# A change to a kernel

A Trainium2 kernel in raw Bass. Each change is traced through the code before it is run; then its result is given, and at the end why.

## The inputs

From the reference program:

~~~python
D_MODEL = 1024
BATCH = 1
SEQ = 128
DEPTH = 1
DEC_BATCH = 1
DEC_SEQ = 256
PAST_LEN = 128
GRID_W = 64
EPS = 1e-6
GLA_HEADS = 4
GLA_DK = 64
GLA_DV = 128
GLA_GATE_RANK = 16
GLA_GATE_NORM = 16.0
GLA_CHUNK = 32
GLA_KEY_W = GLA_HEADS * GLA_DK
GLA_VAL_W = GLA_HEADS * GLA_DV
MLA_HEADS = 4
Q_LORA = 256
KV_LORA = 128
NOPE_DIM = 64
ROPE_DIM = 32
V_DIM = 128
QK_DIM = NOPE_DIM + ROPE_DIM
MLA_OUT_W = MLA_HEADS * V_DIM
ROPE_THETA = 10000.0
ATTN_BLOCK = 128
MIX_W = GLA_VAL_W + MLA_OUT_W
IN_WIDTHS = (GLA_KEY_W, GLA_KEY_W, GLA_VAL_W, GLA_VAL_W, GLA_GATE_RANK, GLA_GATE_RANK, Q_LORA, KV_LORA, ROPE_DIM)
D_IN = sum(IN_WIDTHS)
N_EXPERTS = 64
TOP_K = 8
N_GROUPS = 8
TOPK_GROUPS = 4
D_EXPERT = 256
ROUTED_SCALE = 2.5
MOE_BLOCK = 128
kernel_name = 'hybrid_gla_mla_moe_diffusion_step'
~~~

The reference program's inputs, by name, type and shape:

~~~text
x_prompt: float32 [1, 128, 1024]
x_sample: float32 [1, 256, 1024]
c: float32 [1, 1024]
state_gla_fwd: float32 [1, 1, 4, 64, 128]
state_gla_bwd: float32 [1, 1, 4, 64, 128]
cache_mla_ckv: float32 [1, 1, 128, 128]
cache_mla_krope: float32 [1, 1, 128, 32]
c_ctx: float32 [1024]
w_ada: float32 [1, 1024, 6144]
b_ada: float32 [1, 6144]
g_norm1: float32 [1, 1024]
g_norm2: float32 [1, 1024]
w_in: float32 [1, 1024, 1984]
w_gk_fwd: float32 [1, 16, 256]
b_gk_fwd: float32 [1, 256]
w_gk_bwd: float32 [1, 16, 256]
b_gk_bwd: float32 [1, 256]
g_gla_out: float32 [1, 128]
g_q_lora: float32 [1, 256]
w_uq: float32 [1, 256, 384]
g_kv_lora: float32 [1, 128]
w_ukv: float32 [1, 128, 768]
g_qk_q: float32 [1, 96]
g_qk_k: float32 [1, 96]
w_out: float32 [1, 1024, 1024]
w_router: float32 [1, 1024, 64]
b_router: float32 [1, 64]
w_exp_gate: float32 [1, 64, 1024, 256]
w_exp_up: float32 [1, 64, 1024, 256]
w_exp_down: float32 [1, 64, 256, 1024]
w_sh_gate: float32 [1, 1024, 256]
w_sh_up: float32 [1, 1024, 256]
w_sh_down: float32 [1, 256, 1024]
~~~

## The kernel

This version passes the check below. Parts that the changes do not touch are left out, as marked.

~~~python
from contextlib import ExitStack
import numpy as np
import concourse.bass as bass
from concourse import mybir
F32 = mybir.dt.float32
F32R = mybir.dt.float32r
BF16 = mybir.dt.bfloat16
I32 = mybir.dt.int32
ALU = mybir.AluOpType
ACT = mybir.ActivationFunctionType
AX = mybir.AxisListType
P = 128
D = 1024
NC = D // P
NT = 3
TOK = NT * P
EPS = 1e-6
GH, GDK, GDV = 4, 64, 128
MH, NOPE, ROPE, VD = 4, 64, 32, 128
QK = NOPE + ROPE
QL, KL = 256, 128
NE, NG, TOPG, TOPK, DE = 64, 8, 4, 8, 256
# ... lines 23 to 26 left out
SLOT = 64
JG = 4
NOVER = 48
NJ = NE + NOVER
def shape_constants():
    i = np.arange(P)
    ident = np.eye(P, dtype=np.float32)
    before = (i[:, None] <= i[None, :]).astype(np.float32)
    after = (i[:, None] >= i[None, :]).astype(np.float32)
    strict = (i[:, None] < i[None, :]).astype(np.float32)
    half = ROPE // 4
# ... lines 38 to 46 left out
    over = np.broadcast_to(np.arange(NOVER).astype(np.float32), (P, NOVER))
# ... lines 48 to 54 left out
for _n, _w in (("ident", P), ("before", P), ("after", P), ("strict", P), ("cos", 2 * ROPE), ("sin", 2 * ROPE),
               ("slot", JG * SLOT), ("earlier", NG * NG), ("over", NOVER), ("index", 1), ("sel", 2 * P), ("ones", P)):
# ... lines 57 to 59 left out
RW = {}
_o = 0
for _n, _w in (("g_gla_out", GDV), ("g_q_lora", QL), ("g_kv_lora", KL), ("g_qk_q", QK), ("g_qk_k", QK), ("b_router", NE)):
# ... lines 63 to 69 stand in the diff
def build(nc, A, O, stop=None):
    ctx = ExitStack()
    with ctx:
        base = (nc.sbuf_base + 63) // 64 * 64
        def at(name, off, shape, dt=F32):
            return nc.alloc_sbuf_tensor_at(name, shape, dt, offset=base + int(off * KB))
        def sem(name):
            return ctx.enter_context(nc.semaphore(name))
        keep = at("keep", 0, [P, 3 * P + JG * SLOT])
# ... lines 79 to 126 left out
        ident, strict, ones = (keep[:, k * P:(k + 1) * P] for k in range(3))
# ... lines 128 to 133 left out
        def tc(n):
            return tconst[:, TCW[n][0]:TCW[n][0] + TCW[n][1]]
# ... lines 136 to 164 left out
        sso, vo, ro, to = sm(NT, MH), sm(NT, MH), sm(NT, MH), sm(NT, MH)
# ... lines 166 to 170 left out
        ps = ctx.enter_context(nc.psum_tensor("ps", [P, 8, 512], F32))
# ... lines 172 to 176 left out
        S = {n: sem(n) for n in names}
# ... lines 178 to 187 left out
        h2T = at("h2T", 46, [P, NC, TOK])
        h2h = at("h2h", 10, [P, NT, NC, P], F32R)
        h2l = at("h2l", 22, [P, NT, NC, P], F32R)
        w_shgu = at("w_shgu", 156, [P, 2, NC, DE])
        w_shd = at("w_shd", 172, [P, 2, D])
        sh_sil = at("sh_sil", 180, [P, DE])
        sh_a = [at(f"sh_a{t}", 181 + t, [P, DE]) for t in range(NT)]
        sh_aT = at("sh_aT", 185.25, [P, 2, P])
# ... lines 196 to 202 stand in the diff
        identb = at("identb", 9.625, [P, P], BF16)
        raw_gu = [at(f"raw_gu{k}", 62 + 16 * k, [P, 2, NC, DE]) for k in range(2)]
# ... lines 205 to 219 stand in the diff
        gt2 = at("gt2", 170, [P, 2, D])
        x1_dram = nc.dram_tensor("x1_spill", [P, NT, D], F32, kind="Internal").ap()
        gt2_dram = nc.dram_tensor("gt2_spill", [2, D], F32, kind="Internal").ap()
        rt_used = [0]
        def rtile(*shape):
            n = int(np.prod(shape))
            a = rt[:, rt_used[0]:rt_used[0] + n]
            rt_used[0] += n
            assert rt_used[0] <= 3500
            if len(shape) == 2:
                a = a.rearrange("p (a b) -> p a b", b=shape[1])
            if len(shape) == 3:
                a = a.rearrange("p (a b c) -> p a b c", b=shape[1], c=shape[2])
            return a
        score, select, weight, picked = (rtile(NT, NE) for _ in range(4))
        top2 = rtile(NT * NG, 8)
        gscore, grank, gmask = rtile(NT, NG), rtile(NT, NG), rtile(NT, NG)
        gcmp, gcmp2 = rtile(NT, NG, NG), rtile(NT, NG, NG)
        top8 = rtile(NT, 8)
        wsum = rtile(NT)
        posp, poscount = rtile(NT, NE), rtile(NT, NE)
        cnt, nov, start, end = rtile(1), rtile(1), rtile(1), rtile(1)
        thr, cmpc = rtile(5), rtile(5)
        owner, owner2, offs = rtile(NOVER), rtile(NOVER), rtile(NOVER)
# ... lines 244 to 250 stand in the diff
        names2 = ("x1_in w_router_in shgu_in shd_in g2_in mod_rows gt2_out x1_out bc_ready mixT_sb x1_ready sq_done "
# ... lines 252 to 258 stand in the diff
        raw_dn_in = [sem(f"raw_dn_in{k}") for k in range(2)]
        block = ctx.enter_context(nc.Block())
        lat = [(0, 0), (1, 1), (1, 2)]
# ... lines 262 to 282 left out
        def _(sp):
# ... lines 284 to 334 left out
            def load_gu(slot, e):
                sp.dma_start(raw_gu[slot][:, 0], gate_of(e)).then_inc(raw_gu_in[slot], 16)
                sp.dma_start(raw_gu[slot][:, 1], up_of(e)).then_inc(raw_gu_in[slot], 16)
# ... lines 338 to 341 left out
            def load_dn(slot, e):
                sp.dma_start(raw_dn[slot][:], A["w_exp_down"][0, e].rearrange("(p c) n -> p c n", c=2)).then_inc(raw_dn_in[slot], 16)
# ... lines 344 to 346 left out
            sp.dma_start(w_shgu[:, 0], rows_pc(A["w_sh_gate"][0], DE)).then_inc(S["shgu_in"], 16)
            sp.dma_start(w_shgu[:, 1], rows_pc(A["w_sh_up"][0], DE)).then_inc(S["shgu_in"], 16)
            sp.dma_start(w_shd[:], A["w_sh_down"][0].rearrange("(p c) n -> p c n", c=2)).then_inc(S["shd_in"], 16)
            for t in range(NT):
                sp.wait_ge(S["x1_ready"], t + 1)
                sp.dma_start(x1_dram[:, t], x1[:, t]).then_inc(S["x1_out"], 16)
# ... lines 353 to 355 left out
            load_gu(1, 1)
            def group_loads(g, expert):
                for kind, j in SPLITS:
                    if kind == "gu":
                        sp.wait_ge(S["lo_gu_dve"], 2 * JG * g + 2 * j)
                        sp.wait_ge(S["lo_gu_pool"], 2 * JG * g + 2 * j)
                        load_gu(j % 2, expert(j))
                    else:
# ... lines 364 to 385 stand in the diff
            for s in range(2):
                sp.dma_start(gt2[:, s], gt2_dram[s:s + 1].partition_broadcast(P)).then_inc(S["tail_in"], 16)
            for t in range(NT):
# ... lines 389 to 394 left out
        def _(pe):
            def mm(out, l, r, first, last):
                return nc.tensor.matmul(out, l, r, start=first, stop=last)
# ... lines 398 to 470 left out
            for k in range(4):
                o = open_misc(f"z{k}")
                mm(o[:, 0:TOK], wgk[:, k // 2, k % 2, :], lrT[:], True, True).then_inc(S["misc_done"], 1)
# ... lines 474 to 519 left out
            def scores(t):
                for h in range(MH):
                    o = open_proj(f"s{t}{h}")
                    mm(o[:, 0:TOK], qryT[:, h, t * P:(t + 1) * P], keyT[:, h, P:], True, True).then_inc(S["proj_done"], 1)
# ... lines 524 to 688 left out
            mm(o[0:NE, 0:1], strict[0:NE, 0:NE], nov[0:NE], True, True).then_inc(S["misc_done"], 1)
# ... lines 690 to 697 left out
            mm(o[:, 0:NOVER], ones[0:NE], offs[0:NE], True, True)
            mm(o[:, NOVER:2 * NOVER], tc("index")[0:NE].to_broadcast([NE, P]), owner[0:NE], True, True)
            mm(o[:, 2 * NOVER:2 * NOVER + 1], ones[0:NE], nov[0:NE], True, True).then_inc(S["misc_done"], 1)
            pe.wait_ge(S["misc_sb"], misc_no["tabG"] + 1)
            o = open_misc("tabJ")
            for k, z in enumerate((poT, gaT)):
# ... lines 704 to 716 stand in the diff
                    for t in range(NT):
                        last = mm(ps[:, 6 + c % 2, z * 256:(z + 1) * 256], h[:, t, c, :], pick[:, t, :], t == 0, t == NT - 1)
                last.then_inc(S["gather_done"], 1)
            def gate_slots(g, col):
                pe.wait_ge(S["pickb_ready"], g + 2)
                pe.wait_ge(S["b5_sb"], 5 * g + 5)
                for j in range(JG):
                    for t in range(NT):
                        last = mm(ps[0:SLOT, 5, j * 4:j * 4 + 3], pickb[:, t, j, :], gparts[:, t, col + j, :] if isinstance(col, int)
                                  else gparts[:, t, bass.ds(col + j, 1), :].rearrange("p a b -> p (a b)"), t == 0, t == NT - 1)
                last.then_inc(S["place_mm"], 1)
            def place_slots(g, j):
                pe.wait_ge(S["b5_sb"], 5 * g + 1 + j)
                for t in range(NT):
                    for half in range(2):
                        last = mm(ps[half * SLOT:(half + 1) * SLOT, 5, t * P:(t + 1) * P], pickb[:, t, j, :], identb[:], True, True)
                last.then_inc(S["place_mm"], 1)
            def up(g, j, units):
# ... lines 735 to 748 stand in the diff
            def turn(g, j):
# ... lines 750 to 756 stand in the diff
                for f in range(2):
# ... lines 758 to 781 stand in the diff
            for t in range(NT):
                shared_down(t)
            pe.wait_ge(S["h2s_ready"], 1)
            pe.wait_ge(S["misc_sb"], len(misc))
# ... lines 786 to 792 stand in the diff
                if c >= 2:
                    pe.wait_ge(S["xs_act" if c % 2 == 0 else "xs_dve"], c // 2)
                for z, h in enumerate((h2h, h2l)):
                    for t in range(NT):
                        last = mm(ps[:, 6 + c % 2, z * 256:(z + 1) * 256], h[:, t, c, :], pick[:, t, :], t == 0, t == NT - 1)
                last.then_inc(S["gather_done"], 1)
            pe.wait_ge(S["pickb_ready"], 1)
            for j in range(JG):
# ... lines 801 to 833 stand in the diff
            def own(i):
                chain[0] += 1
                i.then_inc(S["act_chain"], 1)
                act.wait_ge(S["act_chain"], chain[0])
# ... lines 838 to 843 left out
            def take(n, out, w=512, rowsn=P, scale=None):
                act.wait_ge(S["proj_done"], proj_no[n] + 1)
                i = pbank(n, w)[0:rowsn]
                if scale is None:
                    nc.scalar.copy(out, i).then_inc(S["proj_sb"], 1)
# ... lines 849 to 856 left out
            act.sem_inc(S["rn_ln"], 1)
            root(v1, t1, r1)
            for c in range(NC):
                act.wait_ge(S["xT_done"], c + 1)
                nc.scalar.copy(hT[:, c, :], ps[:, 4 + c % 4, 0:TOK]).then_inc(S["xT_sb"], 1)
# ... lines 862 to 868 left out
            act.sem_inc(S["rn_ln"], 1)
# ... lines 870 to 894 left out
            act.sem_inc(S["proj_sb"], 1)
            for t in (1, 2):
                if t == 2:
                    act.wait_ge(S["misc_done"], misc_no["p1T3"] + 1)
                for h in range(MH):
# ... lines 900 to 904 left out
                    act.sem_inc(S["proj_sb"], 1)
# ... lines 906 to 926 left out
            def scores_take(t):
# ... lines 928 to 930 left out
                act.sem_inc(S["proj_sb"], 1)
# ... lines 932 to 942 left out
            for t in range(NT):
                nc.scalar.copy(h2h[:, t], h2[:, t].rearrange("p (j c) -> p c j", c=NC)).then_inc(S["h2h_ready"], 1)
            for t in range(NT):
# ... lines 946 to 948 left out
                nc.scalar.activation(sh_sil[:], mbank(f"sg{t}")[:, 0:DE], ACT.Silu).then_inc(S["sh_sil_ready"], 1)
            def high_gu(g, j, u):
                if u == 0:
                    act.wait_ge(raw_gu_in[j % 2], 32 * (2 * g + j // 2 + 1))
                act.wait_ge(S["gu_used"], 4 * (JG * g + j) + u + 1)
                nc.scalar.copy(wh[u][:].rearrange("p (m c) -> p m c", m=2),
                               raw_gu[j % 2][:, :, 2 * u:2 * u + 2, :].rearrange("p m c n -> p m (c n)"))\
                    .then_inc(S["hi_gu"], 1)
            def high_dn(g, j):
                act.wait_ge(raw_dn_in[j % 2], 16 * (2 * g + j // 2 + 1))
                act.wait_ge(S["dn_used"], 2 * (JG * g + j) + 3)
                nc.scalar.copy(wh[4][:], raw_dn[j % 2][:, 0]).then_inc(S["hi_d4"], 1)
# ... lines 961 to 1029 stand in the diff
            chain = [0]
            def own(i):
                chain[0] += 1
                i.then_inc(S["dve_chain"], 1)
                dve.wait_ge(S["dve_chain"], chain[0])
# ... lines 1035 to 1048 left out
            def ada(n=1):
                for _ in range(n):
# ... lines 1051 to 1055 left out
                    V.tensor_tensor(m, m, ps[0:2, 4, 0:256], ALU.add).then_inc(S["ada2_sb"], 1)
# ... lines 1057 to 1062 left out
            V.tensor_scalar(v1, ss1, 1.0 / D, EPS, ALU.mult, ALU.add).then_inc(S["rn_in"], 1)
# ... lines 1064 to 1068 left out
            V.tensor_copy(mod1[:].rearrange("p (n m) -> p n m", m=512), ps[0:2, 0:4, :]).then_inc(S["mod1_sb"], 1)
# ... lines 1070 to 1082 left out
            V.tensor_scalar(v2[:, 1, :], ss2[:, 1, :], 1.0 / KL, EPS, ALU.mult, ALU.add).then_inc(S["rn_in"], 1)
# ... lines 1084 to 1139 left out
            def qk_norm(z, n, ss, v, t, r, gain, first):
# ... lines 1141 to 1144 left out
                V.tensor_scalar(v, ss, 1.0 / QK, EPS, ALU.mult, ALU.add).then_inc(S["rn_in"], 1)
# ... lines 1146 to 1164 left out
            dve.sem_inc(S["key_ready"], 1)
            ada()
            qk_norm(qry, NT, ssq, vq, tq, rq, gqs[:], False)
            dve.sem_inc(S["qry_ready"], 1)
# ... lines 1169 to 1264 left out
            V.tensor_scalar(vo, sso, 1.0 / GDV, EPS, ALU.mult, ALU.add).then_inc(S["rn_in"], 1)
# ... lines 1266 to 1284 left out
            def norm2(t):
# ... lines 1286 to 1288 left out
                V.tensor_scalar(v3[:, t:t + 1], ss3[:, t:t + 1], 1.0 / D, EPS, ALU.mult, ALU.add).then_inc(S["rn_in"], 1)
                root(v3[:, t:t + 1], t3[:, t:t + 1], r)
                own(V.scalar_tensor_tensor(h2[:, t], x1[:, t], r, mul2[:, s], ALU.mult, ALU.mult))
                V.tensor_tensor(h2[:, t], h2[:, t], add2[:, s], ALU.add).then_inc(S["h2_ready"], 1)
# ... lines 1293 to 1340 left out
            def shared_act(t):
# ... lines 1342 to 1345 left out
                dve.sem_inc(S["sh_a_ready"], 1)
# ... lines 1347 to 1352 left out
            own(V.tensor_scalar(thr[0:NE], tc("over")[0:NE, 1:6], float(SLOT), None, ALU.mult))
            dve.wait_ge(S["misc_sb"], misc_no["cnt"] + 1)
            own(V.tensor_scalar(cmpc[0:NE], thr[0:NE], cnt[0:NE], None, ALU.is_lt))
            V.tensor_reduce(nov[0:NE], cmpc[0:NE], AX.X, ALU.add).then_inc(S["cnt_sb"], 1)
# ... lines 1357 to 1363 left out
            own(V.tensor_scalar(owner2[0:NE], ov, end[0:NE], None, ALU.is_lt))
            own(V.tensor_tensor(owner[0:NE], owner[0:NE], owner2[0:NE], ALU.mult))
            own(V.tensor_scalar(offs[0:NE], ov, start[0:NE], 1.0, ALU.subtract, ALU.add))
            V.scalar_tensor_tensor(offs[0:NE], offs[0:NE], float(SLOT), owner[0:NE], ALU.mult, ALU.mult).then_inc(S["owner_ready"], 1)
            shared_act(2)
            i = take("tabP")
            freed(V.tensor_copy(poT[0:NE].rearrange("p t j -> p (t j)"), i[0:NE, 0:TOK]))
            i = take("tabG")
# ... lines 1372 to 1383 stand in the diff
            own(V.tensor_scalar(posj[:, :, 0:NE], posp, -1.0, None, ALU.add))
            own(V.scalar_tensor_tensor(posj[:, :, NE:NJ], i[:, 0:NT * NOVER].rearrange("p (t j) -> p t j", t=NT), -1.0,
                                       offrow.unsqueeze(1).to_broadcast([P, NT, NOVER]), ALU.add, ALU.subtract))
            V.memset(posj[:, :, NJ:], -1.0)
            V.tensor_copy(gjob[:, :, 0:NE], weight)
            V.memset(gjob[:, :, NJ:], 0.0)
            freed(V.tensor_copy(gjob[:, :, NE:NJ], i[:, NT * NOVER:2 * NT * NOVER].rearrange("p (t j) -> p t j", t=NT)))
# ... lines 1391 to 1396 left out
            dve.sem_inc(S["jobs_ready"], 1)
            dve.wait_ge(S["h2s_ready"], 1)
            for t in range(NT):
# ... lines 1400 to 1403 left out
                for n in range(2):
                    i = take(f"sd{t}{n}")
                    freed(V.tensor_copy(acc[:, t, n * 512:(n + 1) * 512], i))
# ... lines 1407 to 1414 stand in the diff
                V.tensor_tensor(three(wl[u][:]), raw_gu[j % 2][:, :, 2 * u:2 * u + 2, :].rearrange("p m c n -> p m (c n)"),
                                three(wh[u][:].bitcast(F32)), ALU.subtract).then_inc(S["lo_gu_dve"], 1)
            def split_dn(g, j):
                dve.wait_ge(raw_dn_in[j % 2], 16 * (2 * g + j // 2 + 1))
                dve.wait_ge(S["dn_used"], 2 * (JG * g + j) + 4)
                V.tensor_copy(wh[5][:], raw_dn[j % 2][:, 1]).then_inc(S["hi_d5"], 1)
                dve.wait_ge(S["hi_d4"], JG * g + j + 1)
# ... lines 1422 to 1458 stand in the diff
            V.tensor_tensor(pick4, i, k, ALU.is_equal).then_inc(S["pick_ready"], 1)
            V.tensor_tensor(pickb[:], i, k, ALU.is_equal).then_inc(S["pickb_ready"], 1)
            low_gu(0, 0, 0)
# ... lines 1462 to 1521 stand in the diff
                own(V.tensor_tensor(acc[:, t], acc[:, t], gt2[:, min(t, 1)], ALU.mult))
                V.tensor_tensor(x1b[:, t], x1b[:, t], acc[:, t], ALU.add).then_inc(S["y_ready"], 1)
        @block.gpsimd
        def _(pool):
            G = nc.gpsimd
# ... lines 1527 to 1536 left out
            pool.sem_inc(S["krope_ready"], 1)
            pool.wait_ge(S["qe_ready"], 1)
            G.memset(stateP[:], 0.0).then_inc(S["zero_ready"], 1)
            pool.wait_ge(S["g1_ready"], 1)
            pool.wait_ge(S["proj_sb"], proj_no["g2"] + 1)
            G.tensor_tensor(g_sb[:], g_sb[:], gexp[:], ALU.mult).then_inc(S["pool_chain"], 1)
# ... lines 1543 to 1548 left out
            G.tensor_tensor(mul2[:], mul2[:], g2row[:].unsqueeze(1).to_broadcast([P, 2, D]), ALU.mult).then_inc(S["mod_rows"], 1)
            for t in range(NT):
                pool.wait_ge(S["h2h_ready"], t + 1)
                G.tensor_tensor(h2l[:, t], h2[:, t].rearrange("p (j c) -> p c j", c=NC), h2h[:].bitcast(F32)[:, t], ALU.subtract)\
                    .then_inc(S["h2l_ready"], 1)
            pool.wait_ge(S["h2l_ready"], NT)
            pool.sem_inc(S["h2s_ready"], 1)
# ... lines 1556 to 1561 stand in the diff
                    three = lambda w: w.rearrange("p (m c) -> p m c", m=2)
                    G.tensor_tensor(three(wl[u][:]), raw_gu[j % 2][:, :, 2 * u:2 * u + 2, :].rearrange("p m c n -> p m (c n)"),
                                    three(wh[u][:].bitcast(F32)), ALU.subtract).then_inc(S["lo_gu_pool"], 1)
# ... lines 1565 to 1575 stand in the diff
          "g_norm2", "w_in", "w_uq", "w_ukv", "w_out", "w_router", "w_exp_gate", "w_exp_up", "w_exp_down", "w_sh_gate",
          "w_sh_up", "w_sh_down")
def kernel(**inputs):
# ... lines 1579 to 1590 left out
    gates = _np.zeros((32, 2, 2, P), _np.float32)
# ... lines 1592 to 1606 left out
~~~

## The check

Each version is built for the chip and then run in the instruction-level simulator with its race detector on. The run must end, and the outputs must be finite and agree with the reference within bounds. A version can fail by a data race, a semaphore race, a deadlock, NaN or inf, wrong values, a read of memory that it has not written, or a refusal by the build. The simulator fills memory that was never written with NaN and refuses most reads of bytes that still belong to an earlier tile.

## Change 1, to the kernel above

~~~diff
--- before.py
+++ after.py
@@ -63,7 +63,7 @@
     RW[_n] = (_o, _w)
     _o += _w
 ROW_W = _o
-SPLITS = (("gu", 1), ("gu", 2), ("dn", 0), ("gu", 3), ("dn", 1), ("gu", 4), ("dn", 2), ("dn", 3))
+SPLITS = (("gu", 2), ("dn", 1), ("gu", 3), ("dn", 2), ("gu", 4), ("dn", 3), ("gu", 5), ("dn", 4))
 KB = 1024
 def rows_pc(w, n):
     return w.rearrange("(p c) n -> p c n", c=NC)
@@ -196,7 +196,7 @@
         acc = at("acc", 34, [P, NT, D])
         rt = at("rt", 142, [P, 3500])
         rtb = at("rtb", 184, [P, 3 * NE + 3 * P], BF16)
-        NJP = NJ + JG
+        NJP = NJ + 2 * JG
         posj = at("posj", 5.5, [P, NT, NJP])
         gparts = at("gparts", 7, [P, NT, NJP, 3], BF16)
         jobs = at("jobs", 9.125, [1, NJP + 4], I32)
@@ -205,15 +205,15 @@
         raw_dn = [at(f"raw_dn{k}", 46 + 8 * k, [P, 2, D]) for k in range(2)]
         wh = [at(f"wh{u}", 94 + 4 * u, [P, D], F32R) for u in range(6)]
         wl = [at(f"wl{u}", 118 + 4 * u, [P, D], F32R) for u in range(6)]
-        xs = at("xs", 142, [P, JG, NC, 2, SLOT], F32R)
-        yh = at("yh", 158, [P, JG, D], F32R)
-        yl = at("yl", 174, [P, JG, D], F32R)
+        xs = [at(f"xs{k}", 142 + 16 * k, [P, JG, NC, 2, SLOT], F32R) for k in range(2)]
+        ys = at("ys", 174, [P, JG, D], F32R)
         pick = at("pick", 190, [P, NT, JG * SLOT], F32R)
         pickb = at("pickb", 193, [P, NT, JG, SLOT], BF16)
         place = at("place", 194.5, [P, JG, TOK], F32R)
-        gu = at("gu", 200.5, [SLOT, 2, DE])
-        act_a = [at("act_a0", 202.5, [SLOT, DE]), at("act_a1", 206.625, [SLOT, DE])]
-        sil = at("sil", 203.5, [SLOT, DE])
+        shared = at("shared", 200.5, [P, D])
+        HI = slice(SLOT, 2 * SLOT)
+        yt, gu, sil = shared[0:SLOT, :], shared[HI, 0:2 * DE], shared[HI, 2 * DE:3 * DE]
+        act_a = [shared[:, 3 * DE:], at("act_a1", 206.625, [P, DE])]
         ast = [at(f"ast{k}", 204.5 + k, [P, 2, 2, SLOT], F32R) for k in range(2)]
         gslot = at("gslot", 206.5, [P, JG])
         x1b = at("x1b", 158, [P, NT, D])
@@ -244,7 +244,7 @@
         poT, gaT = rtile(NT, P), rtile(NT, P)
         offrow, erow = rtile(NOVER), rtile(NJP)
         gjob = rtile(NT, NJP)
-        grow, gcount = rtile(12), rtile(1)
+        grow, gcount = rtile(NOVER // (2 * JG)), rtile(1)
         maskb = rtb[:, 0:3 * NE].rearrange("p (t e) -> p t e", e=NE)
         strictb, onesb = rtb[:, 3 * NE:3 * NE + P], rtb[:, 3 * NE + P:3 * NE + 2 * P]
         ss3, v3, r3, t3 = sm(NT), sm(NT), sm(NT), sm(NT)
@@ -252,7 +252,7 @@
                   "h2_ready h2s_ready score_ready mask_ready bfc_ready pos_sb cnt_sb start_sb owner_ready tab_sb jobs_ready "
                   "shgu_used sh_sil_ready sh_gu_ready sh_a_ready acc_ready h2T_free "
                   "hi_gu lo_gu_dve lo_gu_pool hi_d4 hi_d5 lo_d4 lo_d5 gu_used dn_used gate_up half_up gu_sum silu_done a_ready "
-                  "aT_done ah_done al_done y_done yh_done yl_done pick_ready pickb_ready gather_done xs_done "
+                  "aT_done ah_done al_done y_half y_sum yh_done yl_dve yl_pool zeroed pick_ready pickb_ready gather_done xs_done "
                   "gate_mm gate_sb place_mm place_sb scatter_done acc_done tail_in y_ready y_out tail_ready shared_done xs_act xs_dve b5_sb h2h_ready h2l_ready").split()
         S.update({n: sem(n) for n in names2})
         raw_gu_in = [sem(f"raw_gu_in{k}") for k in range(2)]
@@ -364,22 +364,12 @@
                         sp.wait_ge(S["lo_d4"], JG * g + j + 1)
                         sp.wait_ge(S["lo_d5"], JG * g + j + 1)
                         load_dn(j % 2, expert(j))
-            for kind, j in SPLITS:
-                if (kind, j) in (("gu", 1), ("dn", 0)):
-                    continue
-                if kind == "gu":
-                    sp.wait_ge(S["lo_gu_dve"], 2 * j)
-                    sp.wait_ge(S["lo_gu_pool"], 2 * j)
-                    load_gu(j % 2, j)
-                else:
-                    if j >= 2:
-                        sp.wait_ge(S["lo_d4"], j + 1)
-                        sp.wait_ge(S["lo_d5"], j + 1)
-                    load_dn(j % 2, j)
-            n_groups = sp.value_load(jobs[0:1, NJP:NJP + 1], min_val=NE // JG, max_val=NJ // JG)
-            with sp.Fori(1, n_groups) as g:
-                experts = [sp.value_load(jobs[0:1, bass.ds(g * JG + j, 1)], min_val=0, max_val=NE - 1) for j in range(JG + 1)]
-                group_loads(g, lambda j: experts[j])
+            n_rounds = sp.value_load(jobs[0:1, NJP:NJP + 1], min_val=NE // (2 * JG), max_val=NJ // (2 * JG))
+            with sp.Fori(0, n_rounds) as r:
+                for half in range(2):
+                    g = 2 * r + half
+                    experts = [sp.value_load(jobs[0:1, bass.ds(g * JG + j, 1)], min_val=0, max_val=NE - 1) for j in range(1, JG + 2)]
+                    group_loads(g, lambda j: experts[j - 1])
             sp.wait_ge(S["tail_ready"], 1)
             sp.wait_ge(S["x1_out"], 16 * NT)
             sp.dma_start(x1b[:], x1_dram).then_inc(S["tail_in"], 16)
@@ -704,13 +694,10 @@
                 for t in range(NT):
                     last = mm(o[:, (k * NT + t) * NOVER:(k * NT + t + 1) * NOVER], z[0:NE, t, :], owner[0:NE], True, True)
             last.then_inc(S["misc_done"], 1)
-            def gather(g):
+            def gather_chunk(g, c):
                 pe.wait_ge(S["pick_ready"], g + 2)
-                for c in range(NC):
-                    gather_chunk(g, c)
-            def gather_chunk(g, c):
                 if c < 2:
-                    pe.wait_ge(S["acc_done"], 6 * g + 5 + c)
+                    pe.wait_ge(S["acc_done"], 6 * g + 11 + c)
                 else:
                     pe.wait_ge(S["xs_act" if c % 2 == 0 else "xs_dve"], 4 * g + 4 + c // 2)
                 for z, h in enumerate((h2h, h2l)):
@@ -735,14 +722,14 @@
                 for u in units:
                     if u == 0:
                         pe.wait_ge(S["gu_sum"], JG * g + j + 1)
-                        if j == 0:
-                            pe.wait_ge(S["xs_act"], 4 * g + 4)
-                            pe.wait_ge(S["xs_dve"], 4 * g + 4)
+                    if j % JG == 0:
+                        pe.wait_ge(S["xs_act"], JG * g + j + u + 1)
+                        pe.wait_ge(S["xs_dve"], JG * g + j + u + 1)
                     pe.wait_ge(S["lo_gu_dve" if u % 2 == 0 else "lo_gu_pool"], 2 * JG * g + 2 * j + u // 2 + 3)
                     for cc in range(2):
                         c = 2 * u + cc
                         for w in (wh[u], wl[u]):
-                            last = mm(ps[:, j % 2, :], xs[:, j, c].rearrange("p a b -> p (a b)"),
+                            last = mm(ps[:, j % 2, :], xs[(half + j // JG) % 2][:, j % JG, c].rearrange("p a b -> p (a b)"),
                                       w[:].rearrange("p (m c n) -> p m c n", m=2, c=2)[:, :, cc, :],
                                       c == 0 and w is wh[u], c == NC - 1 and w is wl[u])
                     last.then_inc(S["gu_used"], 1)
@@ -750,7 +737,7 @@
                 pe.wait_ge(S["a_ready"], JG * g + j + 2)
                 pe.wait_ge(S["al_done"], JG * g + j + 1)
                 for f in range(2):
-                    last = nc.tensor.transpose(ps[:, 4, f * SLOT:(f + 1) * SLOT], act_a[j % 2][:, f::2], ident[0:SLOT, 0:SLOT])
+                    last = mm(ps[:, 4, f * SLOT:(f + 1) * SLOT], act_a[j % 2][HI, f::2], ident[HI, SLOT:2 * SLOT], True, True)
                 last.then_inc(S["aT_done"], 1)
             def down(g, j):
                 pe.wait_ge(S["al_done"], JG * g + j + 2)
@@ -758,24 +745,24 @@
                     pe.wait_ge(S["lo_d4" if f == 0 else "lo_d5"], JG * g + j + 3)
                     for n in range(2):
                         if f == 0:
-                            pe.wait_ge(S["yl_done"], 2 * JG * g + 2 * j + n + 1)
+                            pe.wait_ge(S["y_sum"], 2 * JG * g + 2 * j + n + 1)
                         for w in (wh[4 + f], wl[4 + f]):
                             last = mm(ps[:, 2 + n, :], ast[j % 2][:, f].rearrange("p a b -> p (a b)"), w[:, n * 512:(n + 1) * 512],
                                       f == 0 and w is wh[4], f == 1 and w is wl[5])
                     last.then_inc(S["dn_used"], 1)
             def scatter(g):
-                pe.wait_ge(S["yl_done"], 2 * JG * g + 2 * JG + 2)
-                pe.wait_ge(S["b5_sb"], 5 * g + 5)
+                pe.wait_ge(S["yl_dve"], JG * g + 1)
+                pe.wait_ge(S["yl_pool"], JG * g + 1)
+                pe.wait_ge(S["b5_sb"], 5 * g + 1)
                 for k in range(6):
                     if k < 2:
-                        pe.wait_ge(S["xs_act" if k == 0 else "xs_dve"], 4 * g + 8)
+                        pe.wait_ge(S["xs_act" if k == 0 else "xs_dve"], 4 * g + 4)
                     else:
-                        pe.wait_ge(S["acc_done"], 6 * g + k - 1 + 6)
+                        pe.wait_ge(S["acc_done"], 6 * g + 5 + k)
                     t, n = k // 2, k % 2
                     for j in range(JG):
-                        for y in (yh, yl):
-                            last = mm(ps[:, 6 + k % 2, :], place[:, j, t * P:(t + 1) * P], y[:, j, n * 512:(n + 1) * 512],
-                                      j == 0 and y is yh, j == JG - 1 and y is yl)
+                        last = mm(ps[:, 6 + k % 2, :], place[:, j, t * P:(t + 1) * P], ys[:, j, n * 512:(n + 1) * 512],
+                                  j == 0, j == JG - 1)
                     last.then_inc(S["scatter_done"], 1)
             pe.wait_ge(S["misc_sb"], misc_no["tabJ"] + 1)
             pe.wait_ge(S["proj_sb"], len(proj))
@@ -786,7 +773,6 @@
             pe.sem_inc(S["gu_used"], 4)
             pe.sem_inc(S["dn_used"], 4)
             pe.sem_inc(S["aT_done"], 2)
-            pe.sem_inc(S["scatter_done"], 6)
             pe.wait_ge(S["pick_ready"], 1)
             pe.wait_ge(S["acc_done"], 6)
             for c in range(NC):
@@ -801,33 +787,37 @@
                 for t in range(NT):
                     last = mm(ps[0:SLOT, 5, j * 4:j * 4 + 3], pickb[:, t, j, :], gparts[:, t, j, :], t == 0, t == NT - 1)
             last.then_inc(S["place_mm"], 1)
-            n_groups = pe.value_load(jobs[0:1, NJP:NJP + 1], min_val=NE // JG, max_val=NJ // JG)
-            with pe.Fori(0, n_groups) as g:
-                up(g, 0, range(4))
-                place_slots(g, 0)
-                up(g, 1, range(4))
-                place_slots(g, 1)
-                up(g, 2, range(3))
-                turn(g, 0)
-                up(g, 2, (3,))
-                place_slots(g, 2)
-                down(g, 0)
-                up(g, 3, range(3))
-                turn(g, 1)
-                up(g, 3, (3,))
-                place_slots(g, 3)
-                down(g, 1)
-                turn(g, 2)
-                pe.wait_ge(S["pick_ready"], g + 2)
-                for c in range(4):
-                    gather_chunk(g, c)
-                down(g, 2)
-                turn(g, 3)
-                for c in range(4, NC):
-                    gather_chunk(g, c)
-                gate_slots(g, g * JG + JG)
-                down(g, 3)
-                scatter(g)
+            half = 0
+            up(0, 0, range(4))
+            turn(0, 0)
+            pe.wait_ge(S["zeroed"], 2)
+            n_rounds = pe.value_load(jobs[0:1, NJP:NJP + 1], min_val=NE // (2 * JG), max_val=NJ // (2 * JG))
+            with pe.Fori(0, n_rounds) as r:
+                for half in range(2):
+                    g = 2 * r + half
+                    up(g, 1, range(4))
+                    down(g, 0)
+                    scatter(g)
+                    place_slots(g, 0)
+                    turn(g, 1)
+                    up(g, 2, range(4))
+                    place_slots(g, 1)
+                    down(g, 1)
+                    for c in range(4):
+                        gather_chunk(g, c)
+                    place_slots(g, 2)
+                    turn(g, 2)
+                    up(g, 3, range(4))
+                    place_slots(g, 3)
+                    down(g, 2)
+                    for c in range(4, NC):
+                        gather_chunk(g, c)
+                    gate_slots(g, g * JG + JG)
+                    turn(g, 3)
+                    up(g, 4, range(4))
+                    down(g, 3)
+                    turn(g, 4)
+            scatter(2 * n_rounds)
         @block.scalar
         def _(act):
             chain = [0]
@@ -961,69 +951,66 @@
             def other_half(g, j):
                 act.wait_ge(S["gu_used"], 4 * (JG * g + j) + 8)
                 act.wait_ge(S["a_ready"], JG * g + j + 1)
-                nc.scalar.copy(gu[:].rearrange("p m n -> p (m n)"), ps[SLOT:2 * SLOT, j % 2, :]).then_inc(S["half_up"], 1)
+                nc.scalar.copy(gu, ps[0:SLOT, j % 2, :]).then_inc(S["half_up"], 1)
             def silu(g, j):
                 act.wait_ge(S["gu_sum"], JG * g + j + 3)
-                nc.scalar.activation(sil[:], gu[:, 0], ACT.Silu).then_inc(S["silu_done"], 1)
+                nc.scalar.activation(sil, gu[:, 0:DE], ACT.Silu).then_inc(S["silu_done"], 1)
             def high_a(g, j):
                 act.wait_ge(S["aT_done"], JG * g + j + 3)
                 act.wait_ge(S["dn_used"], 2 * (JG * g + j) + 2)
                 nc.scalar.copy(ast[j % 2][:, :, 0, :], ps[:, 4, 0:2 * SLOT].rearrange("p (f s) -> p f s", f=2))\
                     .then_inc(S["ah_done"], 1)
+            def other_y(g, j):
+                act.wait_ge(S["dn_used"], 2 * (JG * g + j) + 6)
+                act.wait_ge(S["yl_dve"], JG * g + j + 1)
+                act.wait_ge(S["yl_pool"], JG * g + j + 1)
+                for n in range(2):
+                    nc.scalar.copy(yt[:, n * 512:(n + 1) * 512], ps[HI, 2 + n, :]).then_inc(S["y_half"], 1)
             def high_y(g, j):
-                act.wait_ge(S["dn_used"], 2 * (JG * g + j) + 6)
+                act.wait_ge(S["y_sum"], 2 * (JG * g + j) + 4)
                 act.wait_ge(S["scatter_done"], 6 * g + 6)
-                for n in range(2):
-                    nc.scalar.copy(yh[:, j, n * 512:(n + 1) * 512], ps[:, 2 + n, :]).then_inc(S["yh_done"], 1)
+                nc.scalar.copy(ys[0:SLOT, j, :], yt).then_inc(S["yh_done"], 1)
+            def place_take(g, j):
+                act.wait_ge(S["place_mm"], 5 * g + 2 + j)
+                act.wait_ge(S["scatter_done"], 6 * g + 6)
+                nc.scalar.copy(place[:, j, :], ps[:, 5, 0:TOK]).then_inc(S["b5_sb"], 1)
             def tokens(g, c):
                 act.wait_ge(S["gather_done"], NC * (g + 1) + c + 1)
-                nc.scalar.copy(xs[:, :, c], ps[:, 6, :].rearrange("p (z j s) -> p j z s", z=2, j=JG)).then_inc(S["xs_act"], 1)
+                nc.scalar.copy(xs[(half + 1) % 2][:, :, c], ps[:, 6, :].rearrange("p (z j s) -> p j z s", z=2, j=JG)).then_inc(S["xs_act"], 1)
             act.wait_ge(S["shared_done"], 1)
             for u in range(4):
                 high_gu(0, 0, u)
             for c in range(0, NC, 2):
                 act.wait_ge(S["gather_done"], c + 1)
-                nc.scalar.copy(xs[:, :, c], ps[:, 6, :].rearrange("p (z j s) -> p j z s", z=2, j=JG)).then_inc(S["xs_act"], 1)
-            n_groups = act.value_load(jobs[0:1, NJP:NJP + 1], min_val=NE // JG, max_val=NJ // JG)
-            with act.Fori(0, n_groups) as g:
-                for u in range(3):
-                    high_gu(g, 1, u)
-                other_half(g, 0)
-                high_gu(g, 1, 3)
-                silu(g, 0)
-                for u in range(3):
-                    high_gu(g, 2, u)
-                other_half(g, 1)
-                high_gu(g, 2, 3)
-                silu(g, 1)
-                high_dn(g, 0)
-                high_gu(g, 3, 0)
-                high_gu(g, 3, 1)
-                high_a(g, 0)
-                high_gu(g, 3, 2)
-                other_half(g, 2)
-                high_gu(g, 3, 3)
-                silu(g, 2)
-                high_dn(g, 1)
-                high_y(g, 0)
-                high_gu(g, 4, 0)
-                high_gu(g, 4, 1)
-                high_a(g, 1)
-                high_gu(g, 4, 2)
-                other_half(g, 3)
-                high_gu(g, 4, 3)
-                silu(g, 3)
-                high_y(g, 1)
-                high_dn(g, 2)
-                high_a(g, 2)
-                tokens(g, 0)
-                tokens(g, 2)
-                high_y(g, 2)
-                high_dn(g, 3)
-                high_a(g, 3)
-                tokens(g, 4)
-                tokens(g, 6)
-                high_y(g, 3)
+                nc.scalar.copy(xs[0][:, :, c], ps[:, 6, :].rearrange("p (z j s) -> p j z s", z=2, j=JG)).then_inc(S["xs_act"], 1)
+            for u in range(3):
+                high_gu(0, 1, u)
+            other_half(0, 0)
+            high_gu(0, 1, 3)
+            silu(0, 0)
+            high_dn(0, 0)
+            n_rounds = act.value_load(jobs[0:1, NJP:NJP + 1], min_val=NE // (2 * JG), max_val=NJ // (2 * JG))
+            with act.Fori(0, n_rounds) as r:
+                for half in range(2):
+                    g = 2 * r + half
+                    for j in range(1, JG + 1):
+                        high_a(g, j - 1)
+                        for u in range(3):
+                            high_gu(g, j + 1, u)
+                        other_half(g, j)
+                        high_gu(g, j + 1, 3)
+                        silu(g, j)
+                        if j in (2, 3):
+                            place_take(g, 2 * j - 3)
+                        high_dn(g, j)
+                        if j in (2, 3):
+                            tokens(g, 4 * j - 8)
+                        other_y(g, j - 1)
+                        if j in (2, 3):
+                            tokens(g, 4 * j - 6)
+                        if j in (1, 2):
+                            place_take(g, 2 * j - 2)
+                        high_y(g, j - 1)
         @block.vector
         def _(dve):
             V = nc.vector
@@ -1372,12 +1359,12 @@
             freed(V.tensor_copy(gaT[0:NE].rearrange("p t j -> p (t j)"), i[0:NE, 0:TOK]))
             i = take("tabO")
             own(V.tensor_copy(offrow, i[:, 0:NOVER]))
-            own(V.tensor_scalar(grow, tc("over")[:, 0:NOVER // JG], float(JG), i[:, 2 * NOVER:2 * NOVER + 1], ALU.mult, ALU.is_lt))
+            own(V.tensor_scalar(grow, tc("over")[:, 0:NOVER // (2 * JG)], float(2 * JG), i[:, 2 * NOVER:2 * NOVER + 1], ALU.mult, ALU.is_lt))
             own(V.tensor_copy(erow[:, NE:NJ], i[:, NOVER:2 * NOVER]))
             freed(V.memset(erow[:, NJ:], 0.0))
             own(V.tensor_copy(erow[:, 0:NE], slotrow[:, 0:NE]))
             own(V.tensor_reduce(gcount, grow, AX.X, ALU.add))
-            own(V.tensor_scalar(gcount, gcount, float(NE // JG), None, ALU.add))
+            own(V.tensor_scalar(gcount, gcount, float(NE // (2 * JG)), None, ALU.add))
             V.tensor_copy(jobs[0:1, NJP:NJP + 1], gcount[0:1])
             V.tensor_copy(jobs[0:1, 0:NJP], erow[0:1])
             i = take("tabJ")
@@ -1407,8 +1394,10 @@
             dve.wait_ge(S["misc_sb"], len(misc))
             dve.sem_inc(S["shared_done"], 1)
             dve.wait_ge(S["x1_out"], 16 * NT)
-            for s, n in (("lo_gu_dve", 2), ("lo_d4", 2), ("gu_sum", 2), ("a_ready", 1), ("al_done", 1), ("yl_done", 2), ("acc_done", 6)):
+            for s, n in (("lo_gu_dve", 2), ("lo_d4", 2), ("gu_sum", 2), ("a_ready", 1), ("al_done", 1), ("y_sum", 2), ("yl_dve", 1),
+                         ("acc_done", 6)):
                 dve.sem_inc(S[s], n)
+            V.memset(place[:].bitcast(F32), 0.0).then_inc(S["zeroed"], 1)
             def low_gu(g, j, u):
                 dve.wait_ge(S["hi_gu"], 4 * (JG * g + j) + u + 1)
                 three = lambda w: w.rearrange("p (m c) -> p m c", m=2)
@@ -1422,37 +1411,40 @@
                 V.tensor_tensor(wl[4][:], raw_dn[j % 2][:, 0], wh[4][:].bitcast(F32), ALU.subtract).then_inc(S["lo_d4"], 1)
             def sum_up(g, j):
                 dve.wait_ge(S["half_up"], JG * g + j + 1)
-                u = gu[:].rearrange("p m n -> p (m n)")
-                V.tensor_tensor(u, ps[0:SLOT, j % 2, :], u, ALU.add).then_inc(S["gu_sum"], 1)
+                V.tensor_tensor(gu, ps[HI, j % 2, :], gu, ALU.add).then_inc(S["gu_sum"], 1)
             def gated(g, j):
                 dve.wait_ge(S["silu_done"], JG * g + j + 1)
                 dve.wait_ge(S["aT_done"], JG * g + j + 1)
-                V.scalar_tensor_tensor(act_a[j % 2][:], gu[:, 1], gslot[0:SLOT, j:j + 1], sil[:], ALU.mult, ALU.mult)\
+                V.scalar_tensor_tensor(act_a[j % 2][HI], gu[:, DE:], gslot[HI, j % JG:j % JG + 1], sil, ALU.mult, ALU.mult)\
                     .then_inc(S["a_ready"], 1)
-            def place_take(g, j):
-                dve.wait_ge(S["place_mm"], 5 * g + 2 + j)
-                dve.wait_ge(S["scatter_done"], 6 * g + 6)
-                V.tensor_copy(place[:, j, :], ps[:, 5, 0:TOK]).then_inc(S["b5_sb"], 1)
             def low_a(g, j):
                 dve.wait_ge(S["ah_done"], JG * g + j + 1)
                 a = ast[j % 2]
                 V.tensor_tensor(a[:, :, 1, :], ps[:, 4, 0:2 * SLOT].rearrange("p (f s) -> p f s", f=2),
                                 a[:].bitcast(F32)[:, :, 0, :], ALU.subtract).then_inc(S["al_done"], 1)
+            def sum_y(g, j):
+                for n in range(2):
+                    dve.wait_ge(S["y_half"], 2 * (JG * g + j) + n + 1)
+                    h = slice(n * 512, (n + 1) * 512)
+                    V.tensor_tensor(yt[:, h], ps[0:SLOT, 2 + n, :], yt[:, h], ALU.add).then_inc(S["y_sum"], 1)
             def low_y(g, j):
-                for n in range(2):
-                    dve.wait_ge(S["yh_done"], 2 * (JG * g + j) + n + 1)
-                    h = slice(n * 512, (n + 1) * 512)
-                    V.tensor_tensor(yl[:, j, h], ps[:, 2 + n, :], yh[:].bitcast(F32)[:, j, h], ALU.subtract).then_inc(S["yl_done"], 1)
+                dve.wait_ge(S["yh_done"], JG * g + j + 1)
+                V.tensor_tensor(ys[HI, j, 0:512], yt[:, 0:512], ys[:].bitcast(F32)[0:SLOT, j, 0:512], ALU.subtract)                    .then_inc(S["yl_dve"], 1)
+            def add_scattered(g, m):
+                dve.wait_ge(S["scatter_done"], 6 * g + m + 1)
+                dve.wait_ge(S["acc_done"], 6 * g + m + 1)
+                a = acc[:, m // 2, m % 2 * 512:(m % 2 + 1) * 512]
+                V.tensor_tensor(a, a, ps[:, 6 + m % 2, :], ALU.add).then_inc(S["acc_done"], 1)
             def pick_slots(cols_):
                 i = slotrow.rearrange("p (j s) -> p j s", j=JG).unsqueeze(1).to_broadcast([P, NT, JG, SLOT])
                 k = cols_.unsqueeze(3).to_broadcast([P, NT, JG, SLOT])
                 return i, k
             def tokens(g, c):
                 dve.wait_ge(S["gather_done"], NC * (g + 1) + c + 1)
-                V.tensor_copy(xs[:, :, c], ps[:, 7, :].rearrange("p (z j s) -> p j z s", z=2, j=JG)).then_inc(S["xs_dve"], 1)
+                V.tensor_copy(xs[(half + 1) % 2][:, :, c], ps[:, 7, :].rearrange("p (z j s) -> p j z s", z=2, j=JG)).then_inc(S["xs_dve"], 1)
             def gates(n):
                 dve.wait_ge(S["place_mm"], n)
-                V.tensor_reduce(gslot[0:SLOT, :], ps[0:SLOT, 5, 0:4 * JG].rearrange("p (j k) -> p j k", k=4)[:, :, 0:3],
+                V.tensor_reduce(gslot[HI, :], ps[0:SLOT, 5, 0:4 * JG].rearrange("p (j k) -> p j k", k=4)[:, :, 0:3],
                                 AX.X, ALU.add).then_inc(S["b5_sb"], 1)
             pick4 = pick[:].rearrange("p t (j s) -> p t j s", j=JG)
             i, k = pick_slots(posj[:, :, 0:JG])
@@ -1462,60 +1454,55 @@
             low_gu(0, 0, 2)
             for c in range(1, NC, 2):
                 dve.wait_ge(S["gather_done"], c + 1)
-                V.tensor_copy(xs[:, :, c], ps[:, 7, :].rearrange("p (z j s) -> p j z s", z=2, j=JG)).then_inc(S["xs_dve"], 1)
+                V.tensor_copy(xs[0][:, :, c], ps[:, 7, :].rearrange("p (z j s) -> p j z s", z=2, j=JG)).then_inc(S["xs_dve"], 1)
             gates(1)
-            n_groups = dve.value_load(jobs[0:1, NJP:NJP + 1], min_val=NE // JG, max_val=NJ // JG)
-            with dve.Fori(0, n_groups) as g:
-                low_gu(g, 1, 0)
-                low_gu(g, 1, 2)
-                sum_up(g, 0)
-                dve.wait_ge(S["b5_sb"], 5 * g + 1)
-                gated(g, 0)
-                place_take(g, 0)
-                low_gu(g, 2, 0)
-                low_gu(g, 2, 2)
-                sum_up(g, 1)
-                gated(g, 1)
-                place_take(g, 1)
-                split_dn(g, 0)
-                low_gu(g, 3, 0)
-                low_a(g, 0)
-                low_gu(g, 3, 2)
-                sum_up(g, 2)
-                gated(g, 2)
-                place_take(g, 2)
-                split_dn(g, 1)
-                low_y(g, 0)
-                low_gu(g, 4, 0)
-                low_a(g, 1)
-                low_gu(g, 4, 2)
-                sum_up(g, 3)
-                gated(g, 3)
-                place_take(g, 3)
-                i, k = pick_slots(posj[:, :, bass.ds(g * JG + JG, JG)])
-                dve.wait_ge(S["gather_done"], NC * g + NC)
-                V.tensor_tensor(pick4, i, k, ALU.is_equal).then_inc(S["pick_ready"], 1)
-                low_y(g, 1)
-                dve.wait_ge(S["place_mm"], 5 * g + 5)
-                V.tensor_tensor(pickb[:], i, k, ALU.is_equal).then_inc(S["pickb_ready"], 1)
-                split_dn(g, 2)
-                low_a(g, 2)
-                tokens(g, 1)
-                tokens(g, 3)
-                low_y(g, 2)
-                split_dn(g, 3)
-                low_a(g, 3)
-                tokens(g, 5)
-                tokens(g, 7)
-                dve.wait_ge(S["a_ready"], JG * g + JG + 1)
-                gates(5 * g + 6)
-                low_y(g, 3)
-                for m in range(6):
-                    dve.wait_ge(S["scatter_done"], 6 * g + m + 7)
-                    dve.wait_ge(S["acc_done"], 6 * g + m + 1)
-                    a = acc[:, m // 2, m % 2 * 512:(m % 2 + 1) * 512]
-                    V.tensor_tensor(a, a, ps[:, 6 + m % 2, :], ALU.add).then_inc(S["acc_done"], 1)
-            dve.wait_ge(S["acc_done"], 6 * n_groups + 6)
+            i, k = pick_slots(posj[:, :, JG:2 * JG])
+            dve.wait_ge(S["gather_done"], NC)
+            V.tensor_tensor(pick4, i, k, ALU.is_equal).then_inc(S["pick_ready"], 1)
+            low_gu(0, 1, 0)
+            low_gu(0, 1, 2)
+            sum_up(0, 0)
+            dve.wait_ge(S["b5_sb"], 1)
+            gated(0, 0)
+            split_dn(0, 0)
+            n_rounds = dve.value_load(jobs[0:1, NJP:NJP + 1], min_val=NE // (2 * JG), max_val=NJ // (2 * JG))
+            with dve.Fori(0, n_rounds) as r:
+                for half in range(2):
+                    g = 2 * r + half
+                    for j in range(1, JG + 1):
+                        low_a(g, j - 1)
+                        low_gu(g, j + 1, 0)
+                        low_gu(g, j + 1, 2)
+                        sum_up(g, j)
+                        if j == JG:
+                            dve.wait_ge(S["b5_sb"], 5 * g + 6)
+                        gated(g, j)
+                        split_dn(g, j)
+                        if j in (2, 3):
+                            tokens(g, 4 * j - 7)
+                        if j == 1:
+                            for m in range(2):
+                                add_scattered(g, m)
+                        sum_y(g, j - 1)
+                        if j in (2, 3):
+                            tokens(g, 4 * j - 5)
+                        if j == 1:
+                            for m in range(2, 6):
+                                add_scattered(g, m)
+                        if j == 3:
+                            i, k = pick_slots(posj[:, :, bass.ds(g * JG + JG, JG)])
+                            dve.wait_ge(S["place_mm"], 5 * g + 5)
+                            V.tensor_tensor(pickb[:], i, k, ALU.is_equal).then_inc(S["pickb_ready"], 1)
+                            dve.wait_ge(S["a_ready"], JG * g + JG + 1)
+                            gates(5 * g + 6)
+                        if j == JG:
+                            i, k = pick_slots(posj[:, :, bass.ds(g * JG + 2 * JG, JG)])
+                            dve.wait_ge(S["gather_done"], NC * g + 2 * NC)
+                            V.tensor_tensor(pick4, i, k, ALU.is_equal).then_inc(S["pick_ready"], 1)
+                        low_y(g, j - 1)
+            for m in range(6):
+                add_scattered(2 * n_rounds, m)
+            dve.wait_ge(S["acc_done"], 12 * n_rounds + 12)
             dve.sem_inc(S["tail_ready"], 1)
             dve.wait_ge(S["tail_in"], 48)
             for t in range(NT):
@@ -1556,6 +1543,7 @@
             pool.wait_ge(S["shared_done"], 1)
             pool.sem_inc(S["lo_gu_pool"], 2)
             pool.sem_inc(S["lo_d5"], 2)
+            pool.sem_inc(S["yl_pool"], 1)
             def low_gu(g, j):
                 for u in (1, 3):
                     pool.wait_ge(S["hi_gu"], 4 * (JG * g + j) + u + 1)
@@ -1565,11 +1553,24 @@
             def low_dn(g, j):
                 pool.wait_ge(S["hi_d5"], JG * g + j + 1)
                 G.tensor_tensor(wl[5][:], raw_dn[j % 2][:, 1], wh[5][:].bitcast(F32), ALU.subtract).then_inc(S["lo_d5"], 1)
+            def low_y(g, j):
+                pool.wait_ge(S["lo_d5"], JG * g + j + 4)
+                pool.wait_ge(S["yh_done"], JG * g + j + 1)
+                G.tensor_tensor(ys[HI, j, 512:], yt[:, 512:], ys[:].bitcast(F32)[0:SLOT, j, 512:], ALU.subtract)                    .then_inc(S["yl_pool"], 1)
             low_gu(0, 0)
-            n_groups = pool.value_load(jobs[0:1, NJP:NJP + 1], min_val=NE // JG, max_val=NJ // JG)
-            with pool.Fori(0, n_groups) as g:
-                for kind, j in SPLITS:
-                    (low_gu if kind == "gu" else low_dn)(g, j)
+            pool.wait_ge(S["x1_out"], 16 * NT)
+            G.memset(ys[:].bitcast(F32), 0.0).then_inc(S["zeroed"], 1)
+            low_gu(0, 1)
+            low_dn(0, 0)
+            n_rounds = pool.value_load(jobs[0:1, NJP:NJP + 1], min_val=NE // (2 * JG), max_val=NJ // (2 * JG))
+            with pool.Fori(0, n_rounds) as r:
+                for half in range(2):
+                    g = 2 * r + half
+                    for j in range(1, JG + 1):
+                        low_gu(g, j + 1)
+                        low_dn(g, j)
+                        low_y(g, j - 1)
+                        pool.wait_ge(S["yl_pool"], JG * g + j + 1)
 _OUTS = [("y_prompt", (1, P, D)), ("y_sample", (1, 2 * P, D)), ("new_fwd", (1, 1, GH, GDK, GDV)),
          ("new_bwd", (1, 1, GH, GDK, GDV)), ("new_ckv", (1, 1, P, KL)), ("new_krope", (1, 1, P, ROPE))]
 _WHOLE = ("x_prompt", "x_sample", "state_gla_fwd", "state_gla_bwd", "cache_mla_ckv", "cache_mla_krope", "w_ada", "b_ada",
~~~

### Trace

1. Hunks in order.
- `SPLITS` shifts to gu 2..5, dn 1..4.
- `NJP` 116→120; `xs` becomes two buffers; `yh`/`yl` merge into `ys`; `shared` holds `yt`, `gu`, `sil`, `act_a[0]`.
- `grow` shrinks; `y_half`, `y_sum`, `yl_dve`, `yl_pool`, `zeroed` arrive.
- SP: the unrolled first group is removed; rounds of two groups.
- PE: waits of `gather_chunk`, `up`, `turn` (now a matmul), `down`, `scatter`; a new order in which `scatter(g)` consumes group g-1; a final scatter.
- ACT: `other_y`, `high_y`, `place_take`, `tokens`.
- DVE: `grow`, seeds, `sum_y`, `low_y`, `add_scattered`, order.
- Pool: memset of `ys`, half of `low_y`.

2. Space. `posj` takes 1440 bytes from 5.5 KiB and ends at 6.91, below 7. `gparts` takes 2160 and ends at 9.109, below 9.125. `jobs` takes 496 and ends at 9.609, below `identb` at 9.625. `xs` covers 142–174, `ys` 174–190, `pick` to 193, `pickb` to 194.5, `place` to 200.5, `shared` to 204.5, `ast` to 206.5, and `act_a1` ends at 207.625 as before. The printed rtile sizes total about 3288 of 3500. These close.

3. Indices. A round is 8 jobs, at most 14 rounds, so g reaches 27. SP loads job 27*4+5 = 113. `pick_slots` at `g * JG + 2 * JG` covers 116..119, within 120. `grow` gives ceil(extra/8) over 6 columns, plus 8. Padding `posj` is -1 and `gjob` 0, so extra jobs add nothing.

4. SP `value_load` of `jobs`: the removed loop had waited on `lo_gu_dve` and so lay behind the DVE's `jobs` writes. Now the load follows `load_gu(1, 1)`. Is it ordered? DVE performs `dve.sem_inc(S["jobs_ready"], 1)` after the writes, and no printed engine waits on it. PE, ACT and Pool reach their loads behind `pick_ready` or `shared_done`. The SP lines just before `load_gu(1, 1)` are left out, so whether SP takes `jobs_ready` there is not visible. It remains a risk, without a finding.

5. SP waits. gu 2 needs `lo_gu_dve` >= 4: seed 2 plus prologue `low_gu(0,0)`. dn 1 needs `lo_d4` >= 2, the seed. dn 4 needs 5, after split 2. `high_gu(g,5)` needs 32*(2g+3) on slot 1: gu 1, 3, 5 supply three loads. `high_dn(g,4)` needs 16*(2g+3) on slot 0: dn 0, 2, 4. Closed.

6. `xs` rotation. `up(g,4)` reads `xs[(half+1)%2]` and waits `xs_act` and `xs_dve` >= 4g+4+u+1, exactly chunks 2u and 2u+1 of the next group. Can `tokens` overwrite a buffer still read? It follows `gather_done`, and PE issued that gather after `up(g-1,3)`; the Trainium skill's tensor-engine page says matmuls complete in program order. `half` in `place_slots` is local to that function and does not disturb the closure.

7. Banks 6 and 7. `scatter(0)` k=0,1 wait `xs_act`, `xs_dve` >= 4. k=2 waits `acc_done` >= 7: seed 6 plus `add_scattered(0,0)`. k=5 waits 10. Gather chunks 0 and 1 wait 11 and 12, the adds for k=4 and 5. At the end the count is 6+6*(2n+1) = 12n+12, the waited value. The read-after-write wait 6g+m+1 is the same slice's previous add.

8. First scatter reads `place` and `ys` before any job fills them. `V.memset(place...)` and `G.memset(ys...)` each raise `zeroed`, and PE waits for 2. Both memsets follow `x1_out` and the shared expert work. Not an uninitialised read.

9. y path. `other_y(g,j)` waits for `dn_used` 2k+6 (down k complete), `yl_dve` and `yl_pool` k+1 (`low_y` k-1 finished with `yt`). `sum_y` follows each `y_half`. `high_y` waits `y_sum` 2k+4 and `scatter_done` 6g+6, so `ys` is no longer read. Both `low_y` halves wait `yh_done` k+1. `scatter(g+1)` waits 4g+5 on both, all four jobs. `down(k)` waits `y_sum` 2k+n+1, clearing its bank. `place` is duplicated in both partition halves, so one 128-row product adds high and low: the same sum as before.

10. Partitions. `gu`, `sil`, `gslot` and `act_a` sit at 64–127; `yt` and the first half of `ys` at 0–63. Every two-SBUF-input DVE op starts both inputs in one quadrant, as the vector page asks. `turn` multiplies by `ident[HI, 64:128]`, an identity, giving 128×64 in bank 4. Does Pool's `low_y` pass, reading partitions 0–63 and writing 64–127? The Trainium skill's GPSIMD page says each core works on its native 16 partitions but does not say that an output may not start elsewhere. It is an exposed access, not a shown refusal.

11. Bank 5 and `b5_sb`. `gates(1)` gives 1; four ACT `place_take` give 5g+2..5g+5; `gates` gives 5g+6 after `gate_slots`, which itself waits 5g+5. The two producers alternate in a forced order. `gslot` is rewritten after `a_ready` 4g+5, and `gated(g,4)` waits 5g+6.

12. Deadlock, trip 0. PE `up(1)`, `down(0)`, scatter. DVE reaches the first two adds after `split_dn(1)`, which needs `dn_used` 6 and `hi_d4` 2; ACT supplies the latter from `down(0)` f=0. k=2,3 then run; `sum_y(0)` needs `other_y(0)`, which needs only `down(0)`; adds 2..5 release k=4,5. ACT's `place_take(0)` and `high_y(0)` stand after `other_y(0)`, so no cycle.
Gather chunks 0–3 need `tokens(0)`, `tokens(1)`, placed after `silu(2)` and `split_dn(2)`, both fed by `down(1)`. Place 2 needs `place_take(1)`, already earlier on ACT.
Chunk 4 needs `tokens(2)`; chunk 6 needs `tokens(4)`, behind `place_take(3)` and `high_dn(3)`, both supplied by `place3` and `down(2)`. Gate needs `pickb` after `place_mm` 5g+5. `turn(4)` needs `gated(4)`, whose gates precede it. A middle trip has the same offsets; after the last, only `scatter(2n)` remains, and its six adds follow.

13. `shared` hazards: `other_half` waits `a_ready` k+1, so `gated(k-1)` has finished with `gu` and `sil`. `act_a` reuse waits `aT_done` k+1, turn k-2. `ast` reuse waits `dn_used` 2k+2, down k-2. Closed.

14. Tail. `x1b` and `gt2` overlay `xs[1]` and `ys`; SP waits `tail_ready`, behind every scatter and thus every read and write there.

15. Weighing. The counts traced above close. The riskiest new accesses are SP's earlier read of `jobs`, whose guarding line may be among those left out, and Pool's shifted output. The riskiest fully visible one, the first scatter over `place` and `ys`, is closed by `pe.wait_ge(S["zeroed"], 2)`. The forecast is a pass, with a data race on `jobs` as the main alternative.

Verdict before the run: it passes the check (chance of passing: 70 in 100).

### Result

The version passed the check.

## Why change 1 passed

A near version failed with a data race:

~~~text
RaceCondition: Single-core race (core 0)
WRITE(ys_145) without proper synchronization with prior op READ(x1_106) that updates x1_out to 16, but this WRITE only waited on x1_out >= 0. The prior op is SDMA packets on HWDGE queue of SP (qSPDynamicHW) engines 0,1,2,3,4,5,6,7,8,9,10,11,12,13,14,15 (#57 on engine 0).
Prior Instruction I-246 :  SP DMACopy wait:S[x1_ready]>=1 out=[dt.float32@x1_spill_set:[[3072, 128], [1, 1024]]] in=[dt.float32@x1_106_set:[[3072, 128], [1, 1024]]] queue=qSPDynamicHW mode=Copy oob_is_err=True cce_op=AluOpType.bypass single_packet=False ant_dge_precooked=True  update:S[x1_out]+=16
[cut]
~~~

From that version to this one:

~~~diff
--- before.py
+++ after.py
@@ -1555,7 +1555,9 @@
                 G.tensor_tensor(wl[5][:], raw_dn[j % 2][:, 1], wh[5][:].bitcast(F32), ALU.subtract).then_inc(S["lo_d5"], 1)
             def low_y(g, j):
+                pool.wait_ge(S["lo_d5"], JG * g + j + 4)
                 pool.wait_ge(S["yh_done"], JG * g + j + 1)
                 G.tensor_tensor(ys[HI, j, 512:], yt[:, 512:], ys[:].bitcast(F32)[0:SLOT, j, 512:], ALU.subtract)                    .then_inc(S["yl_pool"], 1)
             low_gu(0, 0)
+            pool.wait_ge(S["x1_out"], 16 * NT)
             G.memset(ys[:].bitcast(F32), 0.0).then_inc(S["zeroed"], 1)
             low_gu(0, 1)
@@ -1569,4 +1571,5 @@
                         low_dn(g, j)
                         low_y(g, j - 1)
+                        pool.wait_ge(S["yl_pool"], JG * g + j + 1)
 _OUTS = [("y_prompt", (1, P, D)), ("y_sample", (1, 2 * P, D)), ("new_fwd", (1, 1, GH, GDK, GDV)),
          ("new_bwd", (1, 1, GH, GDK, GDV)), ("new_ckv", (1, 1, P, KL)), ("new_krope", (1, 1, P, ROPE))]
~~~

The easiest place to break is Pool's new early write `G.memset(ys[:].bitcast(F32), 0.0)`. `ys` starts at 174 and reuses bytes of `x1`, which SP may still be spilling with `sp.dma_start(x1_dram[:, t], x1[:, t])`. The address of `x1` is not printed; the message supplies the overlap by naming WRITE(ys_145) against READ(x1_106).

The line that keeps it right is `pool.wait_ge(S["x1_out"], 16 * NT)`, that is 48, all three spills. The near version lacked it, and the message says the write "only waited on x1_out >= 0".

Pool's earlier `pool.wait_ge(S["shared_done"], 1)` does not cover this, because DVE raises `shared_done` just before its own `dve.wait_ge(S["x1_out"], 16 * NT)`.

In the kernel before the change, `yh` and `yl` spanned 158 to 190. Their first writers, `high_y` and DVE's `low_y`, ran downstream of DVE's seeds and so behind DVE's wait. The memset bypasses that path.

The rule is a DMA page's: the full completion count, not a partial one, shows that a DMA is done with its bytes. The near diff also adds waits on `lo_d5` and `yl_pool`; the message does not concern them, and their removal alone is not run.

On a chip. No chip run of this version is shown, and a pass in the simulator leaves that open.

The trace in hindsight. Step 8 came nearest: "Both memsets follow x1_out and the shared expert work" is true, but it asked only about unwritten memory. It never asked which live bytes `ys` covers, and step 15 credits `zeroed`, which orders PE's reads after the memset and not the memset after the spill.

Step 12 is false in "both fed by down(1)": `silu(2)` waits on `gu_sum`, fed by `up(g, 2, range(4))`; `split_dn(2)` is fed by `down(1)`. The deadlock conclusion survives, since that `up` precedes `down(1)` on PE. Its "adds 2..5 release k=4,5" is too wide: by the waits of step 7, adds 2 and 3 release k=4 and k=5, and adds 4 and 5 take their results.

Step 4 rests on left-out SP lines; the pass settles its `jobs` doubt for the simulator, as it does step 10's doubt over Pool's shifted output. The other recounted values hold.

When a change adds an early clear of a reused SBUF region on another engine, check that this engine is ordered after every outstanding DMA reading the old bytes, for instance by its own wait or through a semaphore that another engine raises after its own wait for them; a semaphore raised by a second engine before that engine's own DMA wait does not by itself carry the order.
